# A change to a kernel

A Trainium2 kernel in raw Bass. Each change is traced through the code before it is run; then its result is given, and at the end why.

## The inputs

From the reference program:

~~~python
D_MODEL = 1024
BATCH = 1
SEQ = 512
DEPTH = 2
DEC_BATCH = 8
DEC_SEQ = 1
PAST_LEN = 256
PAGE_SIZE = 128
D_PLE = 256
N_AB_LAYERS = (DEPTH + 1) // 2
N_C_LAYERS = DEPTH // 2
H_A = 8
HD_A = 64
D_A = H_A * HD_A
D_B = D_MODEL - D_A
CONV_B = 3
D_RNN = D_MODEL
N_BLK_C = 8
BS_C = D_RNN // N_BLK_C
CONV_C = 4
LRU_C = 8.0
D_FF = 2816
Q_BLOCK = 128
N_NORMS = 7
EPS = 1e-6
NEG = -1e30
D_IN_AB = 3 * D_A + H_A + 3 * D_B
AB_SPLITS = (D_A, 2 * D_A, 3 * D_A, 3 * D_A + H_A, 3 * D_A + H_A + D_B, 3 * D_A + H_A + 2 * D_B)
kernel_name = 'fox_conv_rglru_hybrid_step'
~~~

The reference program's inputs, by name, type and shape:

~~~text
x_prompt: float32 [1, 512, 1024]
x_sample: float32 [8, 1, 1024]
p_prompt: float32 [2, 1, 512, 256]
p_sample: float32 [2, 8, 1, 256]
cache_k: float32 [20, 1, 128, 8, 64]
cache_v: float32 [20, 1, 128, 8, 64]
cache_logf: float32 [20, 1, 128, 8]
state_conv_b: float32 [8, 1, 2, 512]
state_conv_c: float32 [8, 1, 3, 1024]
state_h_c: float32 [8, 1, 1024]
page_table: int32 [8, 2]
norms: float32 [2, 7, 1024]
ffn1_wi: float32 [2, 1024, 5632]
ffn1_wo: float32 [2, 2816, 1024]
ffn2_wi: float32 [2, 1024, 5632]
ffn2_wo: float32 [2, 2816, 1024]
ple_w_pe: float32 [2, 256, 1024]
ple_w_pg: float32 [2, 1024, 1024]
ab_w_in: float32 [1, 1024, 3080]
ab_b_f: float32 [1, 8]
ab_conv_w: float32 [1, 3, 512]
ab_w_out: float32 [1, 1024, 1024]
c_w_in: float32 [1, 1024, 2048]
c_conv_w: float32 [1, 4, 1024]
c_conv_b: float32 [1, 1024]
c_w_rg: float32 [1, 8, 128, 128]
c_b_rg: float32 [1, 1024]
c_w_ig: float32 [1, 8, 128, 128]
c_b_ig: float32 [1, 1024]
c_lam: float32 [1, 1024]
c_w_out: float32 [1, 1024, 1024]
~~~

## The kernel

This version passes the check below. Parts that the changes do not touch are left out, as marked.

~~~python
import math
from contextlib import ExitStack
import numpy as np
import concourse.bass as bass
from concourse import mybir
F32 = mybir.dt.float32
F32R = mybir.dt.float32r
I32 = mybir.dt.int32
ALU = mybir.AluOpType
ACT = mybir.ActivationFunctionType
AXX = mybir.AxisListType.X
P = 128
D = 1024
KC = D // P
SEQ, DEC = 512, 8
TOK = SEQ + DEC
HALF = TOK // 2
DEPTH = 2
D_FF = 2816
FT = D_FF // P
HID = (14, FT - 14)
HEADS, HD = 8, 64
AC = HEADS * HD // P
D_A = HEADS * HD
CB, CC = 3, 4
LRU_C = 8.0
PLE_K = 256 // P
PAGES, PAGE = 2, 128
PAST = PAGES * PAGE
BH = DEC * HEADS
NN = 7
EPS = 1e-6
NEG = -1e30
QB = SEQ // P
ACCS = 4
UNIT = 2048
RING = 4
STEPS = DEC * PAGES // RING
PARAMS = {}
# ... lines 40 to 45 left out
N_PARAMS = _at
IDENT, MASK, SAME_B, TO_BH, TO_ROWS = 0, P, 2 * P, 2 * P + DEC, 2 * P + DEC + BH
N_CONST = TO_ROWS + AC * P
def decode_step(h):
    return ["dec_s2", "dec_s3", "dec_t", "dec_p", "dec_o0", "dec_o1", "dec_o2", "dec_o3"][h]
B_TILES = {4: [0, 1], 5: [2], 6: [3]}
MIX_HEAD = 7
class Plan:
    def __init__(self):
        self.job, self.units, self.unit, self.last_of, self.size = {}, [], {}, {}, 0
    def add_job(self, name, unit=None):
        self.job[name] = len(self.job)
        if unit is not None:
            self.last_of[unit] = name
    def add_unit(self, name, what):
        size = what[3] * sum(b - a for a, b in what[4])
        self.unit[name] = len(self.units)
        self.units.append((name, self.size, size, what))
        self.size += P * size
    def refills(self):
        return {job: self.unit[u] + 2 for u, job in self.last_of.items() if self.unit[u] + 2 < len(self.units)}
def col(i, n=1):
    return (i * P, (i + n) * P)
# ... lines 69 to 84 left out
    def out_tiles(s, what, ks):
        for m in range(KC):
            pl.add_unit(f"{s}.part{m}", (*what, 0, ks, [col(m)]))
            pl.add_job(f"{s}.part{m}", f"{s}.part{m}")
# ... lines 89 to 99 left out
        for half, k0 in enumerate((0, HID[0])):
# ... lines 101 to 164 left out
        def pair(kind, m):
            pl.add_job(f"{s}.{kind}{m}", f"{s}.{kind}{m}")
            pl.add_job(f"{s}.{kind}{m + 1}", f"{s}.{kind}{m}")
        def gates(m):
            pl.add_unit(f"{s}.ri{m}", ("c_w_ri", 0, 0, 1, [col(2 * m, 4)]))
            for n in (m, m + 1):
                pl.add_job(f"{s}.r{n}", f"{s}.ri{m}")
                pl.add_job(f"{s}.i{n}", f"{s}.ri{m}")
        def gate(m):
            pl.add_unit(f"{s}.gt{m}", ("c_w_in", 0, 0, KC, [col(m, 2)]))
            pair("gt", m)
# ... lines 176 to 195 left out
PLAN = make_plan()
SUBS = 4 * DEPTH
POSTS = [s for s in range(SUBS) if s % 4]
IS_FFN = lambda s: s % 2 == 0
S_AB, S_C = 1, 5
def trunk(nc, weights, params_d, const_d, x_d, p_d, kpages_d, vpages_d, lfpages_d, table_d,
          y_o, k_o, v_o, logf_o, cx_o, cbstate_o, xr_o, ccstate_o, h_o):
    J, U = PLAN.job, PLAN.unit
    REFILL = PLAN.refills()
# ... lines 205 to 207 left out
    with ctx:
        def sb(name, shape, dt=F32):
            return ctx.enter_context(nc.sbuf_tensor(name, shape, dt))
        def sem(name):
            return ctx.enter_context(nc.semaphore(name))
        def overlay(*groups):
            made, most = [], 0
            for group in groups:
                with ExitStack() as own:
                    made += [own.enter_context(nc.sbuf_tensor(n, s, dt)) for n, s, dt in group]
                    most = max(most, sum(4 * math.prod(s[1:]) for _, s, _ in group))
            sb("under_" + groups[0][0][0], [P, (most + 63) // 4])
            return made
# ... lines 221 to 234 left out
        rs_post = sb("rs_post", [P, TOK])
        xsum = sb("xsum", [P, TOK])
        ysum = sb("ysum", [P, TOK])
        xsq = [sb(f"xsq{i}", [P, TOK]) for i in range(2)]
        ysq = [sb(f"ysq{i}", [P, TOK]) for i in range(2)]
        t = [sb(f"t{i}", [P, TOK]) for i in range(2)]
# ... lines 241 to 276 left out
        acc = [ctx.enter_context(nc.psum_tensor(f"acc{i}", [P, 2, 512], F32)) for i in range(ACCS)]
        def par(name, i=0, n=1, parts=P):
            at = PARAMS[name][0] + i
            return params[0:parts, at:at + n]
        def gain(s, which, c, scaled=False):
            src = half_norm if scaled else params
            at = ((s // 4) * NN + which) * KC + c
            return src[:, at:at + 1]
        def pre_gain(s, c):
            return gain(s, (0, 2, 4, 6)[s % 4], c)
        def post_gain(s, c):
            return gain(s, (None, 1, 3, 5)[s % 4], c, scaled=IS_FFN(s - 1))
        def mixed_of(c, early, late):
            return early[:, c, :] if c < 4 else late[:, c, :]
        def gate_buffers(c):
            return (ysq[1], xsq[0], xsq[1]) if c % 2 == 0 else (t[0], t[1], rs_post)
        def cols(ap, half):
            return ap[:, half * HALF:(half + 1) * HALF]
        def two(ap):
            return ap.rearrange("p (a n) -> p a n", a=2)
        def half_of(ap, half):
            return ap[:, :, half * HALF:(half + 1) * HALF]
        def both(ap, half):
            return cols(ap, half).unsqueeze(1).broadcast_to([P, 2, HALF])
        def acc_of(name):
            return acc[J[name] % ACCS]
        def tile_of(j):
            return acc[j % ACCS][:, :, 0:HALF]
# ... lines 305 to 320 left out
        ysq_ready, ysum_added = sem("ysq_ready"), sem("ysum_added")
        xsq_ready, xsum_added = sem("xsq_ready"), sem("xsum_added")
        t_ready, x_ready, ple_x = sem("t_ready"), sem("x_ready"), sem("ple_x")
        acth_ready, actl_ready = sem("acth_ready"), sem("actl_ready")
        silu_ready, h_ready = sem("silu_ready"), sem("h_ready")
        hidh_ready, hidl_ready = sem("hidh_ready"), sem("hidl_ready")
        ph_ready, pl_ready, sig_ready, pe_t = sem("ph_ready"), sem("pl_ready"), sem("sig_ready"), sem("pe_t")
        y_stored = sem("y_stored")
        stored = sem("stored")
        f_z, f_exp, f_log, f_ch = sem("f_z"), sem("f_exp"), sem("f_log"), sem("f_ch")
        ch_hi_ready, ch_lo_ready, ident_ready = sem("ch_hi_ready"), sem("ch_lo_ready"), sem("ident_ready")
        scores_ready, exp_ready, probs_ready = sem("scores_ready"), sem("exp_ready"), sem("probs_ready")
        cx_made, cx_ready, bcx_ready = sem("cx_made"), sem("cx_ready"), sem("bcx_ready")
        mixh_ready, mixl_ready = sem("mixh_ready"), sem("mixl_ready")
        qbd_zero, qbd_ready, kqbd_ready = sem("qbd_zero"), sem("qbd_ready"), sem("kqbd_ready")
        dscores_ready, dexp_ready, dprobs_ready = sem("dscores_ready"), sem("dexp_ready"), sem("dprobs_ready")
        xc_ready, xch_ready, xcl_ready = sem("xc_ready"), sem("xch_ready"), sem("xcl_ready")
        tail_ready = sem("tail_ready")
        tr_done, a_done, a2_ready, ti_ready = sem("tr_done"), sem("a_done"), sem("a2_ready"), sem("ti_ready")
        v_ready, xi_ready, root_ready, gelu_ready = sem("v_ready"), sem("xi_ready"), sem("root_ready"), sem("gelu_ready")
        u_ready = sem("u_ready")
        hs_ready, hg_ready = sem("hs_ready"), sem("hg_ready")
        dve_order, act_order = sem("dve_order"), sem("act_order")
        block = ctx.enter_context(nc.Block())
        def across(s):
            return REFILL[f"{s - 1}.out67.1"]
        ACROSS = [across(s) for s in POSTS]
        def wait_job(eng, name_or_j):
            j = J[name_or_j] if isinstance(name_or_j, str) else name_or_j
            eng.wait_ge(acc_ready, j + 1)
        def wait_drained(eng, name):
            eng.wait_ge(drained[J[name] % ACCS], J[name] // ACCS + 1)
        def drains(ins, name):
            ins.then_inc(drained[J[name] % ACCS], 1)
        stat_order = [f"{s}.{w}" for s in range(SUBS) for w in ("post0", "post1", "pre0", "pre1", "pre")
                      if f"{s}.{w}" in J]
        def rs_count(name):
            return stat_order.index(name) + 1
        def x_count(s, half, c):
            return 2 * KC * POSTS.index(s) + KC * half + c + 1
        def act_count(s, half, c):
            return sum(2 * KC if n % 4 else KC for n in range(s)) + KC * half + c + 1
        def added_count(s, half, c):
            return sum(2 * (KC - 1) if n % 4 else KC - 1 for n in range(s)) + (KC - 1) * half + c
        def ysum_count(s, n):
            return 9 * POSTS.index(s) + n
        def wait_first(eng, s, i):
            for half in range(2):
                wait_drained(eng, f"{s}.first{i // 2}.{half}")
        @block.sync
        def _(sp):
            sp.dma_start(params[:, :], params_d).then_inc(in_params, 16)
            for i in range(4):
                for n in range(2):
                    at, size = PLAN.units[n][1:3]
                    part = slice(i * size // 4, (i + 1) * size // 4)
                    sp.dma_start(raw[n][:, part], weights[at:at + P * size].rearrange("(p n) -> p n", p=P)[:, part])\
                        .then_inc(quarter_loaded[n][i], 16)
                    c = 2 * i + n
                    sp.dma_start(x[:, c, :], x_d[:, c, :]).then_inc(in_x[c], 16)
            def load(n, slot, size, src):
                sp.wait_ge(lo_ready, n - 1)
                sp.dma_start(raw[slot][:, 0:size], src.rearrange("(p n) -> p n", p=P)).then_inc(raw_loaded[slot], 16)
            n = 2
            while n < n_units:
                _, at, size, _ = PLAN.units[n]
                alike = 1
                while n + alike < n_units and PLAN.units[n + alike][2] == size:
                    alike += 1
                pairs = alike // 2
                if pairs >= 2:
                    with sp.Fori(0, pairs) as i:
                        for e in range(2):
                            load(n + e + 2 * i, (n + e) % 2, size,
                                 weights[bass.ds(at + e * P * size + i * (2 * P * size), P * size)])
                    n += 2 * pairs
                else:
                    load(n, n % 2, size, weights[at:at + P * size])
                    n += 1
            for m in range(KC):
                sp.wait_ge(ple_x, KC * (DEPTH - 1) + m + 1)
                sp.dma_start(y_o[:, m, :], x[:, m, :]).then_inc(y_stored, 16)
            sp.wait_ge(y_stored, 16 * KC)
        @block.gpsimd
        def _(pool):
            pool.memset(mean_of[:, :], 1.0 / D).then_inc(consts_made, 1)
            pool.memset(one[:, :], 1.0).then_inc(consts_made, 1)
            pool.memset(eps[:, :], EPS).then_inc(consts_made, 1)
            pool.dma_start(const[:, :], const_d).then_inc(in_const, 16)
            pool.dma_start(table[:, :], table_d).then_inc(in_table, 16)
            def add_squares(s):
                for c in range(1, KC):
                    pool.wait_ge(xsq_ready, act_count(s, 0, c))
                    if c > 1:
                        pool.wait_ge(xsum_added, added_count(s, 0, c - 1))
                    nc.gpsimd.tensor_tensor(xsum[:, :], xsum[:, :], xsq[c % 2][:, :], ALU.add)\
                        .then_inc(xsum_added, 1)
            def add_half(s, half, c):
                pool.wait_ge(xsq_ready, act_count(s, half, c))
                if c > 1:
                    pool.wait_ge(xsum_added, added_count(s, half, c - 1))
                nc.gpsimd.tensor_tensor(cols(xsum, half), cols(xsum, half), cols(xsq[c % 2], half), ALU.add)\
                    .then_inc(xsum_added, 1)
            def across_split(s, part):
                n = across(s)
                size = PLAN.units[n][2]
                if part:
                    pool.wait_ge(hi_ready, n + 1)
                else:
                    pool.wait_ge(across_hi, POSTS.index(s) + 1)
                at = slice(part * size // 2, (part + 1) * size // 2)
                nc.gpsimd.tensor_tensor(w_lo[n % 2][:, at], raw[n % 2][:, at], w_hi[n % 2][:, at].bitcast(F32),
                                        ALU.subtract).then_inc(lo_ready if part else across_lo, 1)
            def begin(s):
                add_half(s, 0, 1)
                across_split(s, 0)
                add_half(s, 0, 2)
                add_half(s, 0, 3)
                across_split(s, 1)
                for c in range(4, KC):
                    add_half(s, 0, c)
                for c in range(1, KC):
                    add_half(s, 1, c)
            def store(out, src):
                pool.dma_start(out, src).then_inc(stored, 16)
                count[0] += 16
            count = [0]
            for s in range(SUBS):
                if s in POSTS:
                    if s % 4 == 3:
                        wait_job(pool, f"{s - 1}.out67.1")
                        pool.dma_start(p_raw[:, :, :], p_d[s // 4]).then_inc(p_loaded, 16)
                    begin(s)
                else:
                    add_squares(s)
                if s % 4 == 3:
                    pool.wait_ge(ph_ready, s // 4 + 1)
                    nc.gpsimd.tensor_tensor(p_lo[:, :, :], p_raw[:, :, :], p_hi[:, :, :].bitcast(F32),
                                            ALU.subtract).then_inc(pl_ready, 1)
                    if s + 1 < SUBS:
                        for m in range(KC):
                            wait_drained(pool, f"{s}.pe{m}")
                            nc.gpsimd.tensor_tensor(x[:, m, :], x[:, m, :], sig[:, m, :], ALU.add).then_inc(ple_x, 1)
                if s == S_AB:
                    pool.wait_ge(x_ready, x_count(s, 1, KC - 1))
                    nc.gpsimd.memset(qbd[:, :, :, :], 0.0).then_inc(qbd_zero, 1)
                    pool.wait_ge(in_table, 16)
                    def gather(step):
                        src = kpages_d if step < STEPS else vpages_d
                        if step:
                            wait_job(pool, f"{s}.dec_{'so'[(step - 1) // STEPS]}{(step - 1) % STEPS}")
                        for i in range(RING):
                            n = step % STEPS * RING + i
                            page = pool.value_load(table[0:1, n:n + 1], min_val=0, max_val=kpages_d.shape[0] - 1)
                            pool.dma_start(ring[:, i, :], src[bass.ds(page, 1), :, :]
                                           .rearrange("a p n -> (a p) n")).then_inc(ring_loaded, 16)
                    gather(0)
                    for n in range(DEC * PAGES):
                        page = pool.value_load(table[0:1, n:n + 1], min_val=0, max_val=kpages_d.shape[0] - 1)
                        b, g = divmod(n, PAGES)
                        pool.dma_start(dlf[b * HEADS:(b + 1) * HEADS, g * PAGE:(g + 1) * PAGE],
                                       lfpages_d[bass.ds(page, 1), :, :].rearrange("a h n -> (a h) n"))\
                            .then_inc(lf_loaded, 16)
                    gather(1)
                    gather(2)
                    for h in range(HEADS):
                        if h < AC:
                            wait_drained(pool, f"{s}.c{h}")
                            wait_drained(pool, f"{s}.x{h}")
                            nc.gpsimd.tensor_tensor(t[0][:, :], t[0][:, :], t[1][:, :], ALU.mult).then_inc(cx_made, 1)
                        for m in B_TILES.get(h, []):
                            wait_drained(pool, f"{s}.b{m}")
                            nc.gpsimd.tensor_tensor(conv[:, m, :], conv[:, m, :], t[m % 2][:, :], ALU.mult)\
                                .then_inc(bcx_ready, 1)
                        if h in (0, 1, 4, 5, 6):
                            gather(3 + h if h < 2 else 1 + h)
                    wait_drained(pool, f"{s}.k3")
                    store(k_o, k[:, :, :])
                    wait_drained(pool, f"{s}.v3")
                    store(v_o, v[:, :, :])
                    pool.wait_ge(f_log, 1)
                    store(logf_o, logf[:, :])
                    pool.wait_ge(cx_ready, AC)
                    store(cx_o, cx_tail[:, :, :])
                    state = par("state_b", 0, AC * (CB - 1) * DEC).rearrange("p (c j b) -> p c j b", c=AC, j=CB - 1)
                    store(cbstate_o, state[:, :, CB - 2, :])
                    pool.wait_ge(stored, count[0])
                if s == S_C:
                    for c in range(KC):
                        pool.wait_ge(xch_ready, c + 1)
                        nc.gpsimd.tensor_tensor(xc_lo[:, c % 4, :], xi[:, c, :], xc_hi[:, c % 4, :].bitcast(F32),
                                                ALU.subtract).then_inc(xcl_ready, 1)
                    pool.wait_ge(tail_ready, KC)
                    store(xr_o, xr_tail[:, :, :])
                    state = par("state_c", 0, KC * (CC - 1) * DEC)\
                        .rearrange("p (c j) -> p c j", c=KC)
                    store(ccstate_o, state[:, :, DEC:(CC - 1) * DEC])
                    for c in range(KC):
                        pool.wait_ge(root_ready, c + 1)
                        pool.wait_ge(xi_ready, c + 1)
                        nc.gpsimd.tensor_tensor(lru_v[:, c, :], lru_v[:, c, :], xi[:, c, :], ALU.mult)\
                            .then_inc(u_ready, 1)
                    pool.wait_ge(hs_ready, 2 * KC)
                    store(h_o, xi[:, :, SEQ - 1:TOK])
                    pool.wait_ge(stored, count[0])
        @block.scalar
        def _(act):
            order = [0]
            def chained(ins):
                order[0] += 1
                ins.then_inc(act_order, 1)
                act.wait_ge(act_order, order[0])
            def split_hi(n, slot, size, before=None):
                act.wait_ge(raw_loaded[slot], 16 * (n // 2) + 16 if isinstance(n, int) else n)
                if before is not None:
                    act.wait_ge(acc_ready, before + 1)
                nc.scalar.activation(w_hi[slot][:, 0:size], raw[slot][:, 0:size], ACT.Copy).then_inc(hi_ready, 1)
            def refill(n):
                split_hi(n, n % 2, PLAN.units[n][2], last_job[n - 2] if n >= 2 else None)
            def done(name):
                if name in REFILL and REFILL[name] not in ACROSS:
                    refill(REFILL[name])
            def split_quarter(n, i):
                part = slice(i * UNIT // 4, (i + 1) * UNIT // 4)
                act.wait_ge(quarter_loaded[n][i], 16)
                nc.scalar.activation(w_hi[n][:, part], raw[n][:, part], ACT.Copy)\
                    .then_inc(quarter_hi if i < 3 else hi_ready, 1)
            act.wait_ge(consts_made, 3)
# ... lines 549 to 551 left out
            def statistics(name, rs):
                wait_job(act, name)
                drains(nc.scalar.activation(two(rs[:, :]), tile_of(J[name]), ACT.Sqrt, bias=eps[:, 0:1]), name)
            def high(s, c):
# ... lines 556 to 563 left out
                if c >= 3:
                    act.wait_ge(xsum_added, added_count(s, 0, c - 2))
                nc.scalar.activation(xsum[:, :] if c == 0 else xsq[c % 2][:, :], x[:, c, :], ACT.Square)\
                    .then_inc(xsq_ready, 1)
            def begin_whole(s):
                for c in range(1 if s else 0, KC):
# ... lines 570 to 575 left out
            def root(name, rs, half):
                wait_job(act, name)
                drains(nc.scalar.activation(cols(rs, half), acc_of(name)[:, 0, 0:HALF], ACT.Sqrt, bias=eps[:, 0:1]), name)
            def high_half(s, half, c):
                act.wait_ge(x_ready, x_count(s, half, c))
                nc.scalar.activation(cols(act_hi[:, c, :], half), cols(x[:, c, :], half), ACT.Copy,
                                     scale=pre_gain(s, c)).then_inc(acth_ready, 1)
            def square_half(s, half, c):
                if c >= 3:
                    act.wait_ge(xsum_added, added_count(s, half, c - 2))
                nc.scalar.activation(cols(xsum if c == 0 else xsq[c % 2], half), cols(x[:, c, :], half), ACT.Square)\
                    .then_inc(xsq_ready, 1)
            def across_half(s, part):
                n = across(s)
# ... lines 590 to 596 left out
                nc.scalar.activation(w_hi[n % 2][:, at], raw[n % 2][:, at], ACT.Copy)\
                    .then_inc(hi_ready if part else across_hi, 1)
            def begin(s):
                root(f"{s}.post0", rs_post, 0)
                done(f"{s - 1}.out45.1")
                square_pair(s - 1, "out45.1")
                for c in (0, 1):
                    high_half(s, 0, c)
                    square_half(s, 0, c)
                across_half(s, 0)
                for c in (2, 3):
                    high_half(s, 0, c)
                    square_half(s, 0, c)
                across_half(s, 1)
                high_half(s, 0, 4)
                square_pair(s - 1, "out67.1")
                for c in (5, 6, 7):
                    high_half(s, 0, c)
                for c in (4, 5, 6, 7):
                    square_half(s, 0, c)
                root(f"{s}.post1", rs_post, 1)
                for c in range(KC):
                    high_half(s, 1, c)
                    square_half(s, 1, c)
                    if c == 4:
                        root(f"{s}.pre0", rs_pre, 0)
                done(f"{s}.first0.1")
                root(f"{s}.pre1", rs_pre, 1)
                done(f"{s}.first1.1")
                if s % 4 == 3:
                    act.wait_ge(p_loaded, 16 * (s // 4 + 1))
                    nc.scalar.activation(p_hi[:, :, :], p_raw[:, :, :], ACT.Copy).then_inc(ph_ready, 1)
# ... lines 629 to 674 left out
                    def straight(i):
                        for e in range(2):
                            j = k0 + 2 * i + e
                            if j == 0 and s % 4 == 0:
                                done(f"{s}.u0")
                            hidden(s, j - k0, (J[f"{s}.g{j}"] if f"{s}.g{j}" in J else None, tile0 + j), e,
                                   lambda: done(f"{s}.u{j}") if j and f"{s}.u{j}" in J else None)
# ... lines 682 to 700 left out
            def hidden_refill(n, last, i):
                slot = n % 2
                act.wait_ge(raw_loaded[slot], 16 * i + 16 * ((n + 2) // 2 + 1))
                act.wait_ge(acc_ready, ACCS * i + (last + 1))
                nc.scalar.activation(w_hi[slot][:, :], raw[slot][:, :], ACT.Copy).then_inc(hi_ready, 1)
            def attention(s):
                act.wait_ge(f_z, 1)
                chained(nc.scalar.activation(xsq[0][0:HEADS, :], t[0][0:HEADS, :], ACT.Abs))
                nc.scalar.activation(xsq[1][0:HEADS, :], xsq[0][0:HEADS, :], ACT.Exp, scale=-1.0).then_inc(f_exp, 1)
                done(f"{s}.f")
                act.wait_ge(in_const, 16)
# ... lines 712 to 723 left out
                def decay_row(h):
                    name = f"{s}.ck{h}"
                    wait_job(act, name)
                    if h:
                        wait_drained(act, f"{s}.s{h - 1}.2")
                    drains(nc.scalar.activation(ckb[:, :], acc_of(name)[:, 0, :], ACT.Copy), name)
                def exponentials(h):
                    for qb in range(QB):
                        w = (qb + 1) * P
                        act.wait_ge(scores_ready, QB * h + qb + 1)
                        nc.scalar.activation(sc[:, qb, 0:w], sc[:, qb, 0:w], ACT.Exp, bias=nmx[:, qb:qb + 1],
                                             accum_out=den[:, qb:qb + 1]).then_inc(exp_ready, 1)
# ... lines 736 to 773 left out
                def conv_hi(c):
                    if c >= 4:
                        wait_job(act, f"{s}.i{c - 4}")
                    act.wait_ge(xc_ready, c + 1)
                    nc.scalar.activation(xc_hi[:, c % 4, :], xi[:, c, :], ACT.Copy).then_inc(xch_ready, 1)
                    nc.scalar.activation(xr_tail[:, c, :], lru_v[:, c, SEQ - CC + 1:TOK], ACT.Copy)\
                        .then_inc(tail_ready, 1)
# ... lines 781 to 818 left out
                def gelu(c):
                    wait_drained(act, f"{s}.gt{c}")
                    nc.scalar.activation(gt[:, c, :], gt[:, c, :], ACT.Gelu_apprx_tanh).then_inc(gelu_ready, 1)
                def mixed_hi(c):
                    act.wait_ge(hg_ready, c + 1)
                    nc.scalar.activation(mixed_of(c, xc_hi, act_hi), t[c % 2][:, :], ACT.Copy).then_inc(mixh_ready, 1)
# ... lines 825 to 838 left out
                    else:
                        wait_drained(act, f"{s}.gate{m}")
                    nc.scalar.activation(sig[:, m, :], sig[:, m, :], ACT.Sigmoid).then_inc(sig_ready, 1)
                    done(f"{s}.gate{m}")
                    if m == KC - 1 and s + 1 < SUBS:
                        wait_job(act, f"{s}.gate{m}")
                        high(s + 1, 0)
                    if m % 4 == 3:
                        done(f"{s}.pe{m}")
            for s in range(SUBS):
                (begin if s % 4 else begin_whole)(s)
                {S_AB: attention, S_C: recurrent}.get(s, ffn if IS_FFN(s) else ple)(s)
        @block.vector
        def _(dve):
            order = [0]
            def chained(ins):
                order[0] += 1
                ins.then_inc(dve_order, 1)
                dve.wait_ge(dve_order, order[0])
            def split_lo(slot, size, n):
                dve.wait_ge(hi_ready, n + 1)
                nc.vector.tensor_tensor(w_lo[slot][:, 0:size], raw[slot][:, 0:size],
                                        w_hi[slot][:, 0:size].bitcast(F32), ALU.subtract).then_inc(lo_ready, 1)
            def refill(n):
                split_lo(n % 2, PLAN.units[n][2], n)
            def done(name):
                if name in REFILL and REFILL[name] not in ACROSS:
                    refill(REFILL[name])
            def log1p(e, parts, tmp, between=lambda: None):
                a, b = tmp
                chained(nc.vector.tensor_scalar(a, e, 2.0, None, ALU.add))
                chained(nc.vector.reciprocal(a, a))
                chained(nc.vector.tensor_tensor(e, e, a, ALU.mult))
                chained(nc.vector.tensor_tensor(a, e, e, ALU.mult))
                chained(nc.vector.tensor_scalar(b, a, 1.0 / 15, None, ALU.mult))
                for odd in (13, 11, 9, 7, 5, 3):
                    if odd == 7:
                        between()
                    chained(nc.vector.scalar_tensor_tensor(out=b, in0=b, scalar=1.0 / odd, in1=a,
                                                           op0=ALU.add, op1=ALU.mult))
                chained(nc.vector.scalar_tensor_tensor(out=e, in0=b, scalar=1.0, in1=e, op0=ALU.add, op1=ALU.mult))
            def split_quarter(n, i):
                part = slice(i * UNIT // 4, (i + 1) * UNIT // 4)
                if i < 3:
                    dve.wait_ge(quarter_hi, 2 * i + n + 1)
                else:
                    dve.wait_ge(hi_ready, n + 1)
                nc.vector.tensor_tensor(w_lo[n][:, part], raw[n][:, part], w_hi[n][:, part].bitcast(F32),
                                        ALU.subtract).then_inc(quarter_lo if i < 3 else lo_ready, 1)
            dve.wait_ge(in_params, 16)
            nc.vector.tensor_scalar(half_norm[:, :], par("norm", 0, DEPTH * NN * KC), 0.5, None, ALU.mult)\
                .then_inc(half_made, 1)
            dve.wait_ge(nl_act, 1)
            e = lru[:, KC:2 * KC]
            log1p(e, P, (lru[:, 2 * KC:3 * KC], lru[:, 3 * KC:4 * KC]))
            chained(nc.vector.tensor_scalar(lru[:, 0:KC], par("lam", 0, KC), -1.0, 0.0, ALU.mult, ALU.max))
            chained(nc.vector.scalar_tensor_tensor(out=lru[:, 0:KC], in0=e, scalar=2.0, in1=lru[:, 0:KC],
                                                   op0=ALU.mult, op1=ALU.add))
            chained(nc.vector.tensor_scalar(lru[:, KC:2 * KC], lru[:, 0:KC], LRU_C / 2, None, ALU.mult))
            chained(nc.vector.tensor_scalar(lru[:, 0:KC], lru[:, 0:KC], -LRU_C / 2, None, ALU.mult))
            chained(nc.vector.tensor_scalar(lru[:, 2 * KC:3 * KC], par("b_rg", 0, KC), 0.5, None, ALU.mult))
            nc.vector.tensor_scalar(lru[:, 3 * KC:4 * KC], par("b_ig", 0, KC), 0.5, None, ALU.mult)\
                .then_inc(nl_made, 1)
            def low(s, c):
                dve.wait_ge(acth_ready, act_count(s, 0, c))
                nc.vector.scalar_tensor_tensor(out=act_lo[:, c, :], in0=x[:, c, :], scalar=pre_gain(s, c),
                                               in1=act_hi[:, c, :].bitcast(F32), op0=ALU.mult,
                                               op1=ALU.subtract).then_inc(actl_ready, 1)
            def begin_whole(s):
                for c in range(1 if s else 0, KC):
                    if s == 0 and c % 2 == 0:
                        split_quarter(0, c // 2)
                    low(s, c)
                    if s == 0 and c % 2 == 0:
                        split_quarter(1, c // 2)
                wait_drained(dve, f"{s}.pre")
                nc.vector.reciprocal(rs_pre[:, :], rs_pre[:, :]).then_inc(rs_ready, 1)
                dve.wait_ge(rs_ready, rs_count(f"{s}.pre"))
            def invert(name, rs, half):
                wait_drained(dve, name)
                nc.vector.reciprocal(cols(rs, half), cols(rs, half)).then_inc(rs_ready, 1)
                dve.wait_ge(rs_ready, rs_count(name))
            def scale_half(s, half, c):
                nc.vector.scalar_tensor_tensor(out=cols(t[c % 2], half), in0=cols(y[:, c, :], half),
                                               scalar=post_gain(s, c), in1=cols(rs_post, half), op0=ALU.mult,
                                               op1=ALU.mult).then_inc(t_ready, 1)
            def join_half(s, half, c):
                dve.wait_ge(t_ready, x_count(s, half, c))
                nc.vector.tensor_tensor(cols(x[:, c, :], half), cols(x[:, c, :], half), cols(t[c % 2], half), ALU.add)\
                    .then_inc(x_ready, 1)
            def low_half(s, half, c):
                dve.wait_ge(acth_ready, act_count(s, half, c))
                nc.vector.scalar_tensor_tensor(out=cols(act_lo[:, c, :], half), in0=cols(x[:, c, :], half),
                                               scalar=pre_gain(s, c), in1=cols(act_hi[:, c, :], half).bitcast(F32),
                                               op0=ALU.mult, op1=ALU.subtract).then_inc(actl_ready, 1)
            def first_drain(s, u, half):
                name = f"{s}.first{u}.{half}"
                wait_job(dve, name)
                src, rs = tile_of(J[name]), both(rs_pre, half)
                if IS_FFN(s):
                    ins = nc.vector.tensor_tensor(half_of(gu[u], half), src, rs, ALU.mult)
                elif s == S_AB:
                    ins = nc.vector.scalar_tensor_tensor(out=half_of(q[:, 2 * u:2 * u + 2, :], half), in0=src,
                                                         scalar=HD ** -0.5, in1=rs, op0=ALU.mult, op1=ALU.mult)
                else:
                    out = lru_v if s == S_C else sig
                    ins = nc.vector.tensor_tensor(half_of(out[:, 2 * u:2 * u + 2, :], half), src, rs, ALU.mult)
                drains(ins, name)
            def begin(s):
                invert(f"{s}.post0", rs_post, 0)
                dve.wait_ge(half_made, 1)
                out_pair(s - 1, "out45.1")
                scale_half(s, 0, 0)
                scale_half(s, 0, 1)
                join_half(s, 0, 0)
                join_half(s, 0, 1)
                done(f"{s - 1}.out45.1")
                low_half(s, 0, 0)
                add_pair(s - 1, "out45.1")
                for c in range(2, KC):
                    scale_half(s, 0, c)
                    low_half(s, 0, c - 1)
                    join_half(s, 0, c)
                    if c == 4:
                        out_pair(s - 1, "out67.1")
                    if c == 6:
                        add_pair(s - 1, "out67.1")
                low_half(s, 0, KC - 1)
                invert(f"{s}.post1", rs_post, 1)
                scale_half(s, 1, 0)
                for c in range(KC):
                    join_half(s, 1, c)
                    if c < KC - 1:
                        scale_half(s, 1, c + 1)
                    low_half(s, 1, c)
                    if c == 4:
                        invert(f"{s}.pre0", rs_pre, 0)
                        first_drain(s, 0, 0)
                    if c == 6:
                        first_drain(s, 1, 0)
                invert(f"{s}.pre1", rs_pre, 1)
                first_drain(s, 0, 1)
                done(f"{s}.first0.1")
                first_drain(s, 1, 1)
                done(f"{s}.first1.1")
            def scaled(out, name):
                wait_job(dve, name)
                drains(nc.vector.tensor_tensor(two(out), tile_of(J[name]), two(rs_pre[:, :]), ALU.mult), name)
            def hidden(s, j, e, gate, up, tile, unit_lo):
                if gate is not None:
                    for out, (a, wait, _) in ((gs[e], gate), (us[e], up)):
                        dve.wait_ge(acc_ready, wait)
                        nc.vector.tensor_tensor(two(out), acc[a][:, :, 0:HALF], two(rs_pre[:, :]), ALU.mult)\
                            .then_inc(drained[a], 1)
                unit_lo()
                dve.wait_ge(silu_ready, tile + 1)
                if gate is not None:
                    dve.wait_ge(drained[up[0]], up[2])
                else:
                    wait_first(dve, s, 2 * e)
                nc.vector.tensor_tensor(us[e], us[e], gs[e], ALU.mult).then_inc(h_ready, 1)
                dve.wait_ge(h_ready, tile + 1)
                dve.wait_ge(hidh_ready, tile + 1)
                pick = (lambda z: z[:, j, :]) if isinstance(j, int) else \
                    (lambda z: z[:, j, :].rearrange("p a n -> p (a n)"))
                nc.vector.tensor_tensor(pick(hid_lo), us[e], pick(hid_hi).bitcast(F32), ALU.subtract)\
                    .then_inc(hidl_ready, 1)
            def out_pair(s, pair):
                name = f"{s}.{pair}"
                half, at = int(pair[-1]), 6 if pair.startswith("out67") else 4
                out = half_of(y[:, at:at + 2, :], half)
                wait_job(dve, name)
                drains(nc.vector.tensor_tensor(out, tile_of(J[name]), out, ALU.add) if IS_FFN(s) else
                       nc.vector.tensor_copy(out, tile_of(J[name])), name)
            def add_square(s, m):
                dve.wait_ge(ysq_ready, KC * POSTS.index(s + 1) + m + 1)
                if m > 1:
                    dve.wait_ge(ysum_added, ysum_count(s + 1, m - 1))
                nc.vector.tensor_tensor(ysum[:, :], ysum[:, :], ysq[m % 2][:, :], ALU.add).then_inc(ysum_added, 1)
            def add_pair(s, pair):
                half, e = int(pair[-1]), pair.startswith("out67")
                dve.wait_ge(ysq_ready, KC * POSTS.index(s + 1) + 5 + e + 2 * half)
                for i in range(1 if e else 2):
                    dve.wait_ge(ysum_added, ysum_count(s + 1, 3 + 2 * e + 3 * half + i))
                    nc.vector.tensor_tensor(cols(ysum, half), cols(ysum, half), cols(ysq[e], i), ALU.add)\
                        .then_inc(ysum_added, 1)
            def outputs(s):
                for m in range(4):
                    name = f"{s}.out{m}"
                    wait_job(dve, name)
                    out = two(y[:, m, :])
                    drains(nc.vector.tensor_tensor(out, tile_of(J[name]), out, ALU.add) if IS_FFN(s) else
                           nc.vector.tensor_copy(out, tile_of(J[name])), name)
                    if m:
                        add_square(s, m)
                    done(name)
                for pair in ("out45.0", "out67.0"):
                    out_pair(s, pair)
                    add_pair(s, pair)
            def ffn(s):
                tile0 = FT * (s // 2)
                k0 = 0
                for half in range(2):
                    pairs = HID[half] // 2
                    def straight(i):
                        for e in range(2):
                            j = k0 + 2 * i + e
                            if f"{s}.g{j}" not in J:
                                hidden(s, j - k0, e, None, None, tile0 + j, lambda: None)
                                continue
                            g, u = J[f"{s}.g{j}"], J[f"{s}.u{j}"]
                            if j == 0:
                                done(f"{s}.u0")
                            hidden(s, j - k0, e, (g % ACCS, g + 1, g // ACCS + 1), (u % ACCS, u + 1, u // ACCS + 1),
                                   tile0 + j, lambda: done(f"{s}.u{j}") if j else None)
                    first = 0
                    if half == 0:
                        straight(0)
                        first = 1
                    j0 = k0 + 2 * first
                    base = J[f"{s}.g{j0}"]
                    unit = U[f"{s}.in{j0}"]
                    with dve.Fori(0, pairs - 1 - first) as i:
                        for e in range(2):
                            g, u = base + 2 * e, base + 2 * e + 1
                            hidden(s, bass.ds(2 * i + (2 * first + e), 1), e,
                                   (g % ACCS, ACCS * i + (g + 1), None),
                                   (u % ACCS, ACCS * i + (u + 1), i + (u // ACCS + 1)),
                                   2 * i + (tile0 + j0 + e),
                                   lambda: split_lo((unit + e) % 2, UNIT, 2 * i + (unit + e + 2)))
                    straight(pairs - 1)
                    if half == 0:
                        for m in range(KC):
                            name = f"{s}.part{m}"
                            wait_job(dve, name)
                            drains(nc.vector.tensor_copy(two(y[:, m, :]), tile_of(J[name])), name)
# ... lines 1075 to 1077 left out
            def attention(s):
# ... lines 1079 to 1087 left out
                name = f"{s}.f"
                z, mag, e = t[0][0:HEADS, :], xsq[0][0:HEADS, :], xsq[1][0:HEADS, :]
                wait_job(dve, name)
                drains(nc.vector.tensor_tensor(two(z), acc_of(name)[0:HEADS, :, 0:HALF], two(rs_pre[0:HEADS, :]),
# ... lines 1092 to 1097 left out
                def first_keys():
                    for m in (0, 1):
                        scaled(k[:, m, :], f"{s}.k{m}")
                        done(f"{s}.k{m}")
# ... lines 1102 to 1297 left out
                def mixed_lo(c):
                    dve.wait_ge(hg_ready, c + 1)
                    dve.wait_ge(mixh_ready, KC + c + 1)
                    nc.vector.tensor_tensor(mixed_of(c, xc_lo, act_lo), t[c % 2][:, :],
                                            mixed_of(c, xc_hi, act_hi).bitcast(F32), ALU.subtract)\
                        .then_inc(mixl_ready, 1)
# ... lines 1304 to 1349 left out
            for s in range(SUBS):
                (begin if s % 4 else begin_whole)(s)
                {S_AB: attention, S_C: recurrent}.get(s, ffn if IS_FFN(s) else ple)(s)
        @block.tensor
        def _(pe):
            def claim(j, turn=None):
                if turn is not None:
                    pe.wait_ge(drained[j % ACCS], turn)
                elif j >= ACCS:
                    pe.wait_ge(drained[j % ACCS], j // ACCS)
                return acc[j % ACCS]
            def chunk(a, slot, at, hi, lo, first, last, width=P):
                for n, (w, m) in enumerate(((w_hi, hi), (w_hi, lo), (w_lo, hi))):
                    for half in range(2):
                        ins = nc.tensor.matmul(a[0:width, half, 0:HALF], w[slot][:, at:at + width],
                                               m[:, half * HALF:(half + 1) * HALF],
                                               start=first and n == 0, stop=last and n == 2)
                return ins
            def parts(hi, lo):
                return lambda c: (hi[:, c, :], lo[:, c, :])
            act_in = parts(act_hi, act_lo)
            def tile(j, slot, ks, at, inp, turn=None, wait=None, width=P):
                a = claim(j, turn)
                for c in range(ks):
                    if wait is not None:
                        wait(c)
                    ins = chunk(a, slot, at(c), *inp(c), c == 0, c == ks - 1, width)
                ins.then_inc(acc_ready, 1)
            def wait_unit(n):
                pe.wait_ge(lo_ready, n + 1)
            def pair(s, names, unit, ks=KC, tiles=2, inp=None):
                n = U[f"{s}.{unit}"]
                wait_unit(n)
                for i, name in enumerate(names):
                    tile(J[f"{s}.{name}"], n % 2, ks, lambda c: (c * tiles + i) * P, inp or act_in)
            def k_outer(jobs, units, inp, wait_hi, wait_lo, chunks=range(KC), before_last=lambda: None):
                accs = [claim(j) for j in jobs]
                def product(n, c, w, part, start, stop):
                    unit = units[n // 2]
                    at = (2 * c + n % 2) * P
                    for half in range(2):
                        ins = nc.tensor.matmul(accs[n][:, half, 0:HALF], w[unit % 2][:, at:at + P],
                                               part[:, half * HALF:(half + 1) * HALF], start=start, stop=stop)
                    return ins
                def wait_split(c, n, quarter, ready):
                    unit = units[n // 2]
                    if n % 2 == 0:
                        if unit < 2 and c % 2 == 0 and c < 6:
                            pe.wait_ge(quarter, c + n // 2 + 1)
                        elif c == (6 if unit < 2 else chunks[0]):
                            pe.wait_ge(ready, unit + 1)
# ... lines 1401 to 1417 left out
            def mean_half(name, parts):
                a = claim(J[name])
                for i, part in enumerate(parts):
                    ins = nc.tensor.matmul(a[:, 0, 0:HALF], mean_of[:, :], part, start=i == 0,
                                           stop=i == len(parts) - 1)
                ins.then_inc(acc_ready, 1)
            def post(s, half):
                pe.wait_ge(ysum_added, ysum_count(s, 9 if half else 6))
                pe.wait_ge(ysq_ready, KC * POSTS.index(s) + (8 if half else 6))
                mean_half(f"{s}.post{half}", [cols(ysum, half), cols(ysq[1], 1)])
            def pre_half(s, half):
                pe.wait_ge(xsum_added, added_count(s, half, KC - 1))
                mean_half(f"{s}.pre{half}", [cols(xsum, half)])
            def half_pair(name, unit, half, chunks, inp, wait_hi=None, wait_lo=None, before=None, after=None):
                accs = claim(J[name])
                for i, c in enumerate(chunks):
                    if before is not None:
                        before(i)
                    hi, lo = inp(c)
                    hi, lo = cols(hi, half), cols(lo, half)
                    for k, (w, part, wait) in enumerate(((w_hi, hi, wait_hi), (w_lo, hi, None), (w_hi, lo, wait_lo))):
                        if wait is not None:
# ... lines 1440 to 1447 left out
            def last_pairs(s, inp):
# ... lines 1449 to 1455 left out
                half_pair(f"{s}.out67.1", n + 1, 1, range(KC), inp,
                          after=lambda i, ins: ins.then_inc(slot_half_free, 1) if i == 3 else None)
            def begin(s, names, units):
                n = U[f"{s}.{units[0]}"]
                hi = lambda half: lambda c: pe.wait_ge(acth_ready, act_count(s, half, c))
                lo = lambda half: lambda c: pe.wait_ge(actl_ready, act_count(s, half, c))
                def across_ready(c):
                    if c == 0:
                        pe.wait_ge(across_hi, POSTS.index(s) + 1)
                        pe.wait_ge(across_lo, POSTS.index(s) + 1)
                    if c == 4:
                        wait_unit(n + 1)
                wait_unit(n)
                half_pair(f"{s}.first0.0", n, 0, range(KC), act_in, hi(0), lo(0),
                          before=lambda i: post(s, 1) if i == 6 else None)
                half_pair(f"{s}.first1.0", n + 1, 0, range(KC), act_in, before=across_ready)
                half_pair(f"{s}.first0.1", n, 1, range(KC), act_in, hi(1), lo(1),
                          before=lambda i: pre_half(s, 0) if i == 1 else None)
                half_pair(f"{s}.first1.1", n + 1, 1, range(KC), act_in,
                          before=lambda i: pre_half(s, 1) if i == 2 else None)
            def begin_whole(s, tiles, units):
                un = [U[f"{s}.{u}"] for u in units]
                def pre():
                    pe.wait_ge(xsum_added, added_count(s, 0, KC - 1))
                    a = claim(J[f"{s}.pre"])
                    for half in range(2):
                        ins = nc.tensor.matmul(a[:, half, 0:HALF], mean_of[:, :], cols(xsum, half),
                                               start=True, stop=True)
                    ins.then_inc(acc_ready, 1)
                k_outer([J[f"{s}.{n}"] for n in tiles[0:3]], un, act_in,
                        lambda c: pe.wait_ge(acth_ready, act_count(s, 0, c)),
                        lambda c: pe.wait_ge(actl_ready, act_count(s, 0, c)), before_last=pre)
                tile(J[f"{s}.{tiles[3]}"], un[1] % 2, KC, lambda c: (2 * c + 1) * P, act_in)
            def ffn(s):
                (begin if s % 4 else begin_whole)(s, ["g0", "u0", "g1", "u1"], ["in0", "in1"])
                tile0 = FT * (s // 2)
                k0 = 0
# ... lines 1493 to 1519 left out
            def mixer_out(s, n0, chunks=range(KC), inp=act_in):
                un = [U[f"{s}.out0"], U[f"{s}.out2"]]
                k_outer([J[f"{s}.out{m}"] for m in range(3)], un, inp,
                        lambda c: pe.wait_ge(mixh_ready, n0 + list(chunks).index(c) + 1),
                        lambda c: pe.wait_ge(mixl_ready, n0 + list(chunks).index(c) + 1), chunks)
                tile(J[f"{s}.out3"], un[1] % 2, KC, lambda c: (2 * c + 1) * P, inp)
                last_pairs(s, inp)
            def attention(s):
                begin(s, ["q0", "q1", "q2", "q3"], ["q0", "q2"])
                n = U[f"{s}.f"]
                wait_unit(n)
# ... lines 1531 to 1651 left out
            def recurrent(s):
                begin(s, ["xr0", "xr1", "xr2", "xr3"], ["xr0", "xr2"])
                def gates(m):
                    n = U[f"{s}.ri{m}"]
# ... lines 1656 to 1673 left out
            def ple(s):
                begin(s, ["gate0", "gate1", "gate2", "gate3"], ["gate0", "gate2"])
                for m in (0, 4):
                    if m:
# ... lines 1678 to 1684 left out
def tiles_at(s, h):
    if h < AC:
        return [f"{s}.c{h}", f"{s}.x{h}"]
    return [f"{s}.b{m}" for m in B_TILES.get(h, [])]
# ... lines 1689 to 1699 left out
def kernel(**inputs):
# ... lines 1701 to 1704 left out
    def feature_major(m):
        return m.T.reshape(m.shape[1] // P, P, m.shape[0]).transpose(1, 0, 2)
    def by_chunk(m):
        lead = m.shape[:-1]
        return np.moveaxis(m.reshape(*lead, m.shape[-1] // P, P), -1, 0)
# ... lines 1710 to 1731 left out
    const[0:HEADS, TO_BH:TO_BH + BH] = np.tile(np.eye(HEADS), (1, DEC))
    const[0:BH, TO_ROWS:TO_ROWS + AC * P] = np.tile(np.repeat(np.eye(HEADS), HD, axis=1), (DEC, 1))
# ... lines 1734 to 1747 left out
    for name, value in host.items():
        value = np.ascontiguousarray(value)
        arrays[f"in_{name}"] = value
        args.append(nc.dram_tensor(f"in_{name}", value.shape, mybir.dt.from_np(value.dtype), kind="ExternalInput").ap())
    for name, shape in outs.items():
        args.append(nc.dram_tensor(f"out_{name}", shape, F32, kind="ExternalOutput").ap())
# ... lines 1754 to 1756 left out
    def tokens_of(m):
        return m.transpose(2, 1, 0).reshape(m.shape[2], -1)
# ... lines 1759 to 1772 left out
~~~

## The check

Each version is built for the chip and then run in the instruction-level simulator with its race detector on. The run must end, and the outputs must be finite and agree with the reference within bounds. A version can fail by a data race, a semaphore race, a deadlock, NaN or inf, wrong values, a read of memory that it has not written, or a refusal by the build. The simulator fills memory that was never written with NaN and refuses most reads of bytes that still belong to an earlier tile.

## Change 1, to the kernel above

~~~diff
--- before.py
+++ after.py
@@ -415,12 +415,6 @@
                         pool.wait_ge(xsum_added, added_count(s, 0, c - 1))
                     nc.gpsimd.tensor_tensor(xsum[:, :], xsum[:, :], xsq[c % 2][:, :], ALU.add)\
                         .then_inc(xsum_added, 1)
-            def add_half(s, half, c):
-                pool.wait_ge(xsq_ready, act_count(s, half, c))
-                if c > 1:
-                    pool.wait_ge(xsum_added, added_count(s, half, c - 1))
-                nc.gpsimd.tensor_tensor(cols(xsum, half), cols(xsum, half), cols(xsq[c % 2], half), ALU.add)\
-                    .then_inc(xsum_added, 1)
             def across_split(s, part):
                 n = across(s)
                 size = PLAN.units[n][2]
@@ -431,16 +425,6 @@
                 at = slice(part * size // 2, (part + 1) * size // 2)
                 nc.gpsimd.tensor_tensor(w_lo[n % 2][:, at], raw[n % 2][:, at], w_hi[n % 2][:, at].bitcast(F32),
                                         ALU.subtract).then_inc(lo_ready if part else across_lo, 1)
-            def begin(s):
-                add_half(s, 0, 1)
-                across_split(s, 0)
-                add_half(s, 0, 2)
-                add_half(s, 0, 3)
-                across_split(s, 1)
-                for c in range(4, KC):
-                    add_half(s, 0, c)
-                for c in range(1, KC):
-                    add_half(s, 1, c)
             def store(out, src):
                 pool.dma_start(out, src).then_inc(stored, 16)
                 count[0] += 16
@@ -450,7 +434,8 @@
                     if s % 4 == 3:
                         wait_job(pool, f"{s - 1}.out67.1")
                         pool.dma_start(p_raw[:, :, :], p_d[s // 4]).then_inc(p_loaded, 16)
-                    begin(s)
+                    across_split(s, 0)
+                    across_split(s, 1)
                 else:
                     add_squares(s)
                 if s % 4 == 3:
@@ -931,6 +916,12 @@
                 nc.vector.scalar_tensor_tensor(out=cols(act_lo[:, c, :], half), in0=cols(x[:, c, :], half),
                                                scalar=pre_gain(s, c), in1=cols(act_hi[:, c, :], half).bitcast(F32),
                                                op0=ALU.mult, op1=ALU.subtract).then_inc(actl_ready, 1)
+            def add_half(s, half, c):
+                dve.wait_ge(xsq_ready, act_count(s, half, c))
+                if c > 1:
+                    dve.wait_ge(xsum_added, added_count(s, half, c - 1))
+                nc.vector.tensor_tensor(cols(xsum, half), cols(xsum, half), cols(xsq[c % 2], half), ALU.add)\
+                    .then_inc(xsum_added, 1)
             def first_drain(s, u, half):
                 name = f"{s}.first{u}.{half}"
                 wait_job(dve, name)
@@ -959,11 +950,15 @@
                     scale_half(s, 0, c)
                     low_half(s, 0, c - 1)
                     join_half(s, 0, c)
+                    if 2 < c < 6:
+                        add_half(s, 0, c - 2)
                     if c == 4:
                         out_pair(s - 1, "out67.1")
                     if c == 6:
                         add_pair(s - 1, "out67.1")
                 low_half(s, 0, KC - 1)
+                for c in range(4, KC - 1):
+                    add_half(s, 0, c)
                 invert(f"{s}.post1", rs_post, 1)
                 scale_half(s, 1, 0)
                 for c in range(KC):
@@ -971,11 +966,16 @@
                     if c < KC - 1:
                         scale_half(s, 1, c + 1)
                     low_half(s, 1, c)
+                    if c == 0:
+                        add_half(s, 0, KC - 1)
+                    if c > 1:
+                        add_half(s, 1, c - 1)
                     if c == 4:
                         invert(f"{s}.pre0", rs_pre, 0)
                         first_drain(s, 0, 0)
                     if c == 6:
                         first_drain(s, 1, 0)
+                add_half(s, 1, KC - 1)
                 invert(f"{s}.pre1", rs_pre, 1)
                 first_drain(s, 0, 1)
                 done(f"{s}.first0.1")
~~~

### Trace

1. Hunks in order.
 - Pool `add_half` deleted: touched `xsum`, `xsq[c % 2]`, `xsq_ready`, `xsum_added`.
 - Pool `begin` deleted: 14 half adds plus two `across_split` calls.
 - Pool main loop: for `s in POSTS` only `across_split(s, 0)` and `across_split(s, 1)` remain.
 - Vector `add_half` defined, with the same waits, operands and increment.
 - Vector `begin`, half 0: adds 1, 2, 3 at c = 3, 4, 5; adds 4, 5, 6 after `low_half(s, 0, KC - 1)`.
 - Vector `begin`, half 1: add (0,7) at c = 0; adds (1,1) to (1,6) at c = 2 to 7; (1,7) after the loop, before `invert(f"{s}.pre1", ...)`.

2. Count of adds. Half 0 gets `2 < c < 6` → 1, 2, 3; `range(4, KC - 1)` → 4, 5, 6; then 7. Half 1 gets 1 to 6 and 7. That is 14 per sub-block, matching `2 * (KC - 1)` in `added_count`, and they are issued in index order. With B the base, add (0,c) brings `xsum_added` to B+c and add (1,c) to B+7+c. The counts hold.

3. Does each add see its predecessor's sum? The Trainium skill warns that a Vector read after write on the same engine is not made safe by the drain. For c > 1, `dve.wait_ge(xsum_added, added_count(s, half, c - 1))` waits for exactly the preceding add. For c = 1, `xsum` was written by `square_half(s, half, 0)` on Scalar, and the wait `act_count(s, half, 1)` is base+2 (half 0) or base+10 (half 1), which covers that square and square 1. Add (1,1) need not wait for (0,7): the columns are disjoint. Closed.

4. Is `xsq` overwritten too early? Scalar's `square_half` for c >= 3 waits for add c-2, the last reader of that slot. Square 2 overwrites `xsq[0]` in a half whose last reader was add 6 of an earlier sub-block; that add precedes `pre1` or `pre`, whose job Scalar waited for in `root` or `statistics`. Square 1 on `xsq[1]` is the same with add 7. Closed by the unchanged waits.

5. Could Vector wait for a square that itself waits for a later Vector add? Half 0:
 - c = 2: low 1 needs high 1, issued before `across_half(s, 0)`.
 - c = 3: low 2 needs high 2; then add 1 needs square 1, already issued before `across_half(s, 0)`.
 - c = 4: low 3 needs high 3, which precedes square 3. Add 2 needs square 2, with no add wait. `out_pair` for out67.1 follows.
 - c = 5: low 4 needs high 4, behind square 3, which needs add 1: done at c = 3. Add 3 then needs square 3.
 - c = 6 and 7: low 5 and 6 need high 5 and 6, behind `square_pair(s - 1, "out67.1")`; its product was drained at c = 4. No new add lies between.
 - After low 7: square 4 needs add 2, square 5 needs add 3, both done. Adds 4 and 5 follow; square 6 needs add 4, then add 6. Square 7 needs add 5.
 No cycle. `across_half` and `square_pair` are partly left out, but the Vector instructions around them keep their old order, and the inserted adds wait only for squares already reachable.

6. Next comes `invert(f"{s}.post1", ...)`. Scalar's root comes after square 7, which needs add 5, already issued. PE's `post(s, 1)` sits before chunk 6 of first0.0; it needs act_lo chunks 0 to 5 and `ysum` count 9, all issued earlier. No dependency on add 7. Closed.

7. Half 1:
 - c = 0: low (1,0) needs high (1,0), after post1's root; add (0,7) needs square (0,7), already past.
 - c = 2: add (1,1) needs square (1,1), before high (1,2).
 - c = 3: low needs high 3; add (1,2) needs square 2.
 - c = 4: high 4 is behind square 3, which needs add (1,1): done. Add (1,3) needs square 3. Square 4 needs add (1,2): done, so Scalar reaches root pre0. PE's `pre_half(s, 0)` needs B+7, given at c = 0, and sits before chunk 1 of first0.1. `invert` pre0 can finish.
 - c = 5: high 5 follows that root; add (1,4) needs square 4.
 - c = 7: high 7 is behind square 6, which needs add (1,4): done. Add (1,6) needs square 6.
 - Last: square 7 needs add (1,5), given at c = 6; then add (1,7) gives B+14, and `pre_half(s, 1)` and `invert` pre1 follow.
 No cycle.

8. Waits removed from Pool: does `across_split` now run early? Part 0 still waits `across_hi` and part 1 `hi_ready >= n + 1`. Both come from Scalar after it has written that part of `w_hi`. Scalar's own release wait is in left-out `across_half` lines, but the order Pool takes from it is the same signal. The deleted adds before part 0 waited for square (0,1), which Scalar issues before `across_half(s, 0)`.

9. `lo_ready` has two incrementing engines. Vector's unit n-1 is split in `done(f"{s - 1}.out45.1")`, before join (0,2). High (0,2) waits for that join's `x_ready`, precedes `across_half(s, 1)`, and so precedes Pool's increment for n. The later unit's Vector increment comes after `done(f"{s}.first0.1")`, behind first1.0, whose `across_ready` at c = 4 waits for unit n's `lo_ready`. Order kept.

10. `xsum_added` now mixes Pool (s = 0, 4) and Vector. Pool's first add at s = 4 waits for a square of s = 4, issued by Scalar after s = 3's root pre1, which needs all Vector adds. Vector's first add at s = 1 or 5 waits for a square after the whole block's statistics. No wait can be met by the wrong increment.

11. Pool now reaches later work earlier. At s = 1, is `memset(qbd)` or the `ring` gather unprotected? Overlay lines are left out. `x_ready, x_count(s, 1, KC - 1)` holds Pool until join (1,7), after the last `y` scale and after out67.1 was drained; the remaining add (1,7) reads only separately allocated `xsum` and `xsq`. At s = 3 and 7 `ph_ready` follows Scalar's root pre1. At s = 5 `xch_ready` comes from `conv_hi`, after `begin`. At s = 2 and 6 Pool has no further work, and the next `p_raw` load keeps `wait_job`. The `t[0]` product at s = 1 waits for drains of `c` and `x`. Closed by those waits.

12. Legality: `tensor_tensor` on Vector with two F32 SBUF inputs, all starting at partition 0, so the different-quadrant hazard does not arise. No new buffer.

13. Forecast: no fault found. The riskiest spot is the interleaving with Scalar's lag of two squares, closed by add c-2 being issued before the low that depends on the square needing it; the second is Pool's early `qbd` memset, closed by the `x_ready` wait. A pass is expected, with the hidden overlays as the remaining doubt.

Verdict before the run: it passes the check (chance of passing: 90 in 100).

### Result

The version passed the check. It also gave the right result on a Trainium2 chip.

## Why change 1 passed

A near version deadlocked:

~~~text
DeadlockException: Deadlock detected!
simulate(): machine quiescent with 18 timeline(s) still parked — deadlock:
  core 0 I-1583: parked on SemWait { wait: SyncWait { sync_type: semaphore, id: 145, ant_name: Some("x_ready"), wait_mode: sem_ge_imm, wait_value: Some(8), wait_reg: None }, receive_overhead_ns: 8 }
  core 0 I-16813: parked on SemWait { wait: SyncWait { sync_type: semaphore, id: 125, ant_name: Some("lo_ready"), wait_mode: sem_ge_reg, wait_value: None, wait_reg: Some("SP_tmp_169") }, receive_overhead_ns: 0 }
[cut]
~~~

From that version to this one:

~~~diff
--- before.py
+++ after.py
@@ -951,5 +951,5 @@
                     low_half(s, 0, c - 1)
                     join_half(s, 0, c)
-                    if c > 2:
+                    if 2 < c < 6:
                         add_half(s, 0, c - 2)
                     if c == 4:
@@ -958,5 +958,6 @@
                         add_pair(s - 1, "out67.1")
                 low_half(s, 0, KC - 1)
-                add_half(s, 0, KC - 2)
+                for c in range(4, KC - 1):
+                    add_half(s, 0, c)
                 invert(f"{s}.post1", rs_post, 1)
                 scale_half(s, 1, 0)
~~~

The easiest break is in half 0 of Vector's `begin`. Scalar issues `high_half(s, 0, c)` for c = 5, 6 and 7 before `for c in (4, 5, 6, 7): square_half(s, 0, c)`. Square 4 therefore sits behind `high_half(s, 0, 7)`, which waits for Vector's `join_half(s, 0, 7)`. `if 2 < c < 6:` keeps only adds 1, 2 and 3 in the loop, and their squares precede `high_half(s, 0, 4)`. Adds 4, 5 and 6 follow `low_half(s, 0, KC - 1)`, after that join.

The near version had `if c > 2:`, which puts add 4 at c = 6. Vector then waits in `xsq_ready` for square 4 before it reaches join 7, while Scalar waits for join 7 before square 4. The message fits: `x_count(1, 0, 7)` is 8, the parked wait is `x_ready` at 8, and joins 0 to 6 supply only 7. I-1583 is likely Scalar's `high_half(1, 0, 7)`; the message names no engine. The parked `lo_ready` wait is likely a load behind it.

The rule comes from the code: two in-order queues must not each wait for the other's later instruction. The message confirms the stall.

The trace in hindsight. The forecast was right. Step 5 decided it: "No new add lies between" at c = 6 and 7, with adds 4 to 6 after low 7.

Step 4 is false in "whose last reader was add 6 of an earlier sub-block": `attention` also reads `xsq[0][0:HEADS, :]`, and `gate_buffers` hands out `xsq[0]` and `xsq[1]`.

Step 11 is false in "the remaining add (1,7)": at c = 7 `join_half` precedes `add_half(s, 1, c - 1)`, so adds (1,6) and (1,7) both remain; both use only `xsum` and `xsq`.

Steps 5, 8, 9 and 11 touch left-out lines of `across_half`, `square_pair`, the plan and the overlays. The pass settles those doubts for the simulated run; the stated chip result was also right.

To carry over. When adds move onto an engine that also feeds the producer of their inputs, list the producer's exact issue order and check that no add waits for a square queued behind a `high_half` whose join the adding engine has yet to issue.
